# A change to a kernel

A Trainium2 kernel in raw Bass. Each change is traced through the code before it is run; then its result is given, and at the end why.

## The inputs

From the reference program:

~~~python
D_MODEL = 1024
BATCH = 1
SEQ = 512
DEPTH = 2
D_MIX = D_MODEL
MLA_HEADS = 4
MLA_NOPE = 128
MLA_ROPE = 64
MLA_V = 128
MLA_Q_RANK = 256
MLA_KV_RANK = 128
MLA_WIDTH = MLA_HEADS * MLA_V
ROPE_BASE = 10000.0
Q_BLOCK = 128
RWKV_WIDTH = D_MIX - MLA_WIDTH
RWKV_HEAD = 64
RWKV_HEADS = RWKV_WIDTH // RWKV_HEAD
DECAY_LORA = 64
AAA_LORA = 64
GATE_LORA = 128
GN_EPS = 64e-5
D_FF = 2816
CONV_W = 3
EPS = 1e-6
MLA_SIZES = (MLA_Q_RANK, MLA_KV_RANK, MLA_ROPE)
RWKV_SIZES = (RWKV_WIDTH, RWKV_WIDTH, RWKV_WIDTH, DECAY_LORA, DECAY_LORA, AAA_LORA, AAA_LORA, GATE_LORA)
MLA_IN = MLA_Q_RANK + MLA_KV_RANK + MLA_ROPE
RWKV_IN = 3 * RWKV_WIDTH + 2 * DECAY_LORA + 2 * AAA_LORA + GATE_LORA
D_IN = MLA_IN + RWKV_IN
kernel_name = 'hybrid_mla_rwkv7_convffn_adaln_encoder'
~~~

The reference program's inputs, by name, type and shape:

~~~text
x: float32 [1, 512, 1024]
c: float32 [1, 1024]
positions: int32 [1, 512]
ada_w: float32 [2, 1024, 6144]
ada_b: float32 [2, 6144]
w_in: float32 [2, 1024, 2368]
mla_q_norm: float32 [2, 256]
mla_w_uq: float32 [2, 256, 768]
mla_kv_norm: float32 [2, 128]
mla_w_ukv: float32 [2, 128, 1024]
mla_out_norm: float32 [2, 512]
rwkv_mu: float32 [2, 2, 1920]
rwkv_w0: float32 [2, 2, 512]
rwkv_w2: float32 [2, 2, 64, 512]
rwkv_a0: float32 [2, 2, 512]
rwkv_a2: float32 [2, 2, 64, 512]
rwkv_g2: float32 [2, 128, 512]
rwkv_k_k: float32 [2, 512]
rwkv_k_a: float32 [2, 512]
rwkv_r_k: float32 [2, 8, 64]
rwkv_gn_g: float32 [2, 512]
rwkv_gn_b: float32 [2, 512]
w_out: float32 [2, 1024, 1024]
ffn_w_up: float32 [2, 1024, 5632]
ffn_conv_w: float32 [2, 3, 2816]
ffn_conv_b: float32 [2, 2816]
ffn_w_down: float32 [2, 2816, 1024]
final_norm: float32 [1024]
~~~

## The kernel

This version passes the check below. Parts that the changes do not touch are left out, as marked.

~~~python
import numpy as np
import concourse.bass as bass
from concourse import mybir
from contextlib import ExitStack
F32 = mybir.dt.float32
F32R = mybir.dt.float32r
I32 = mybir.dt.int32
ALU = mybir.AluOpType
ACT = mybir.ActivationFunctionType
AX = mybir.AxisListType
P = 128
DM, SEQ, DEPTH = 1024, 512, 2
# ... lines 13 to 17 left out
RB = RW // P
C = 64
NCH = SEQ // C
# ... lines 21 to 26 left out
NPROJ = 19
NTILE = NPROJ + KD
# ... lines 29 to 42 left out
K_ID, K_ONE, K_BD, K_SWAP, K_CEN, K_GM, K_SCAN, K_FREQ, K_SIGN, K_EPS, K_GNEPS, K_KKEPS, K_HEAD, K_GAIN = (
# ... lines 44 to 47 left out
        self.sem, self.names, self.turn = sem, names, 0
# ... lines 49 to 54 left out
    def at(self, name, rnd):
        return (rnd + 1) * len(self.names) + (self.index[name] + 1)
    def before(self, name, rnd):
        return rnd * len(self.names) + (self.index[name] + 1)
def trunk(nc, x, c, pos, cst, prm, tiles, mlp, ada, mlaw, lora, out):
    ctx = ExitStack()
    with ctx:
# ... lines 62 to 67 left out
        def steps(name, names):
            return Steps(ctx.enter_context(nc.semaphore(name)), names)
# ... lines 70 to 82 left out
        Y, Y_R = two_names("y_mix", KD * SEQ)
        CST = sb("constants", NCST)
# ... lines 85 to 93 left out
        MIX, MIX_R = two_names("mixer_inputs", NF * SEQ)
# ... lines 95 to 97 left out
        PS = [ctx.enter_context(nc.psum_tensor(f"bank{i}", [P, 512], F32)) for i in range(3)]
# ... lines 99 to 103 left out
        yk = lambda k: Y[:, k * SEQ:(k + 1) * SEQ]
        at = lambda t, b: t[:, bass.ds(b * SEQ, SEQ)]
# ... lines 106 to 108 left out
        head_ones = CST[:, K_BD:K_BD + P]
# ... lines 110 to 122 left out
        R0, K0, V0, KK0, XW, XA, XG, LORA = 0, 4, 8, 12, 16, 17, 18, 19
        mix = lambda i: MIX[:, i * SEQ:(i + 1) * SEQ]
# ... lines 125 to 158 left out
        ZR = [[view(WORK, 2048 * p + 1024 * d, NCH, 2, C) for d in range(2)] for p in range(2)]
# ... lines 160 to 170 left out
        LW, AA, PI = [[WORK[:, o + 512 * d:o + 512 * d + 512] for d in range(2)] for o in (17952, 18976, 22048)]
        KDD = LW
# ... lines 173 to 177 left out
        SM = [view(RS, 256 + 128 * i, 2, C) for i in range(2)]
# ... lines 179 to 246 left out
        D2, H2 = range(2), range(2)
        ear_p = steps("ear_p", ["W0", "W1", "A0", "A1"])
        ear_a = steps("ear_a", ["W0", "W1", "l0", "l1", "A0", "A1"])
        pre_a = steps("pre_a", ["Pp0", "Pi0", "Pp1", "Pi1", "f0", "f1"])
        vr_a = steps("vr_a", ["vr"])
        pre_v = steps("pre_v", ["cw0", "cw1"] + [f"{n}{d}" for d in D2 for n in ("z", "zf", "r", "em", "bb", "b")]
                      + [f"{n}{d}" for d in D2 for n in ("kd", "k")])
        bon_v, bon_p = steps("bon_v", ["kbs", "kbr", "bon"]), steps("bon_p", ["BON"])
        tri_p, tri_a = steps("tri_p", ["B0", "B1"]), steps("tri_a", [f"B{d}{e}" for d in D2 for e in D2])
        inv_v = steps("inv_v", ["in", "half", "x1"] + [f"{n}{i}" for i in range(2, 8) for n in "mx"]
# ... lines 257 to 267 stand in the diff
        lane_v = sem("lane_v")
        up_p = steps("up_p", ["g0", "v0", "g1", "v1"])
# ... lines 270 to 281 left out
        def _(sp):
# ... lines 283 to 293 left out
            def load_tile(l, t):
                sp.wait_ge(tile_done.sem, l * NTILE + t + (3 + 1))
                sp.dma_start(ring[t % 3], tiles[l * NTILE + t + 3]).then_inc(ring_in[t % 3], 16)
# ... lines 297 to 307 left out
            for l in range(DEPTH):
# ... lines 309 to 323 left out
                for b in range(RB):
                    for i in range(3):
                        sp.wait_ge(tile_done.sem, l * NTILE + b * 3 + (7 + i + 4))
                        sp.dma_start(ring[(7 + i) % 3], tiles[l * NTILE + b * 3 + (7 + i + 3)]).then_inc(
# ... lines 328 to 341 left out
                    settle(sp, "sp")
                    sp.dma_start(X[:, :].rearrange("p (k t) -> p k t", k=KD), x).then_inc(x_again, 16)
# ... lines 344 to 355 stand in the diff
                    sp.dma_start(MW_IN[q], mlp[u]).then_inc(mlp_in[q], 16)
                def up_tiles(first, count, ada_too):
# ... lines 358 to 387 left out
            for s in range(3):
                sp.wait_ge(ring_in[s], 16 * (DEPTH * NTILE // 3 + 1))
# ... lines 390 to 396 left out
        def _(pe):
            credit(pe, [tile_done, nrm_p, sta_p, att_p, on_p, ear_p, bon_p, tri_p, lev_p, sc_p, tl_p, up_p, dnw_p, down_p])
            mm = pe.matmul
            pe.wait_ge(const_in, 16)
            def mm3(out, w_hi, w_lo, x_hi, x_lo, start, stop):
                mm(out, w_hi, x_hi, start=start, stop=False)
                mm(out, w_hi, x_lo, start=False, stop=False)
                return mm(out, w_lo, x_hi, start=False, stop=stop)
            def own(s, ins, name):
                ins.then_inc(s.sem, s.one(name))
            def rwkv_early(it, b, i):
                n, x = (("W", XW), ("A", XA))[i]
# ... lines 409 to 422 stand in the diff
                    for q in range(2):
                        for e in range(2):
                            rows = slice(64 * e, 64 * e + 64)
                            z = ZR[it % 2][d][rows, c, :, :].rearrange("p a t -> p (a t)")
                            last = mm(PS[5 + e][32 * q:32 * q + 32, c * C:(c + 1) * C],
                                      BK[it % 2][d][rows, c, 0, 32 * q:32 * q + 32], z[:, 32 * q:32 * q + 64], start=True, stop=True)
# ... lines 429 to 436 stand in the diff
                    pe.wait_ge(sc_a.sem, sc_a.at(f"SA{NCH - 1}", it - 1))
                    pe.wait_ge(tl_a.sem, tl_a.at("y", it - 1))
                for d in D2:
                    for m in range(16 * d, 16 * d + 16):
# ... lines 441 to 446 stand in the diff
                        m = 16 * d + i
                        ins = mm(PS[1 + d][64 * d + 32:64 * d + 64, i * 32:i * 32 + 32], LB[0:32, m, 32:64], X0T[0:32, m, :],
                                 start=True, stop=True)
                        if i == 15:
# ... lines 451 to 458 stand in the diff
                        for e in range(2):
                            m = mi(d, e, c)
                            ins = mm(PS[1 + e][64 * e:64 * e + 32, (d * NCH + c) * 32:(d * NCH + c) * 32 + 32], X0T[32:64, m, :],
# ... lines 462 to 469 stand in the diff
            def scan_gram(it, s):
                p = it % 2
                if s:
                    pe.wait_ge(sc_v.sem, sc_v.at(f"G{s - 1}", it))
                else:
                    pe.wait_ge(sc_v.sem, sc_v.before(f"G{NCH - 1}", it))
                    pe.wait_ge(pre_v.sem, pre_v.at("k1", it))
                for d in D2:
                    for e in range(2):
                        rows = slice(64 * e, 64 * e + 64)
                        last = mm(PS[3 + e][:, d * P:(d + 1) * P], BK[p][d][rows, s, :, :], ZR[p][d][rows, s, :, :], start=True, stop=True)
                own(sc_p, last, f"G{s}")
            def scan_tokens(it, b, s):
                p = it % 2
                if s:
                    pe.wait_ge(sc_a.sem, sc_a.at(f"T{s - 1}", it))
                else:
                    pe.wait_ge(sc_a.sem, sc_a.before(f"T{NCH - 1}", it))
                    pe.wait_ge(vr_a.sem, vr_a.at("vr", it))
                for d in D2:
                    pe.transpose(PS[7][:, d * P:(d + 1) * P], BK[p][d][:, s, :, :].rearrange("p a t -> p (a t)"), ident)
                o = (V0 + b) * SEQ + C * (s - 1)
                pe.transpose(PS[7][:, 2 * P:3 * P], MIX[:, o:o + P], ident)
                own(sc_p, pe.transpose(PS[7][:, 3 * P:4 * P], VBR[p][:, C * s:C * s + P], ident), f"K{s}")
            def scan_values(it, s):
                pe.wait_ge(sc_v.sem, sc_v.at(f"G{s}", it))
                pe.wait_ge(sc_a.sem, sc_a.at(f"T{s}", it))
                for d, e in pairs:
                    last = mm(corner(PS[0], d, e), GR[s % 3][:, e, d, 0:C], TV[s % 2][:, 1, d, e * C:(e + 1) * C],
                              start=(d == 0), stop=(s == 0), skip_group_check=True)
                own(sc_p, last, f"L{s}")
# ... lines 501 to 503 left out
            def scan_state(it, s):
                cur = SM[s % 2]
                pe.wait_ge(sc_v.sem, sc_v.at(f"S{s - 1}", it))
                for d, e in pairs:
                    rows = slice(64 * e, 64 * e + 64)
                    last = mm(corner(PS[0], d, e), ZR[it % 2][d][rows, s, 0, :], cur[rows, d, :], start=False, stop=True, skip_group_check=True)
                own(sc_p, last, f"R{s}")
                for d, e in pairs:
                    rows = slice(64 * e, 64 * e + 64)
                    mm(PS[2][rows, natural(s, d)], cur[rows, d, :], ZR[it % 2][d][rows, s, 1, :], start=False, stop=False, skip_group_check=True)
                if s < NCH - 1:
                    mm(PS[1][:, 2 * P:3 * P], ident, cur.rearrange("p d v -> p (d v)"), start=True, stop=False, skip_group_check=True)
            def scan_solve(it, s):
# ... lines 517 to 522 stand in the diff
                              skip_group_check=True)
                own(sc_p, last, f"SA{s}")
            def scan_update(it, s):
                pe.wait_ge(sc_a.sem, sc_a.at(f"SA{s}", it))
                t = TV[s % 2]
                if s < NCH - 1:
                    for d, e in pairs:
                        last = mm(corner(PS[1][:, 2 * P:3 * P], d, e), t[:, 0, d, e * C:(e + 1) * C], t[:, 1, d, e * C:(e + 1) * C],
                                  start=False, stop=True, skip_group_check=True)
                    own(sc_p, last, f"S{s}")
                if s == 0:
                    pe.wait_ge(tl_a.sem, tl_a.before("y", it))
# ... lines 535 to 538 left out
            def tail_centre(it):
                pe.wait_ge(tl_a.sem, tl_a.at("y", it))
                pe.wait_ge(tl_v.sem, tl_v.before("gt", it))
                own(tl_p, mm(PS[5][:, :], centre, YS, start=True, stop=True), "cen")
            def tail_variance(it):
                pe.wait_ge(tl_a.sem, tl_a.at("sq", it))
                own(tl_p, mm(PS[6][:, :], head_ones, YQ, start=True, stop=True), "GV")
            def tail_gate(it, b):
                pe.wait_ge(tl_a.sem, tl_a.at("ln", it))
                own(tl_p, mm(PS[6][:, :], l_rw[:, b, 2, :], mix(XG), start=True, stop=True), "gate")
            def rwkv_round(l, cur, nxt):
                it, new, old = l * RB + cur, l * RB + nxt, l * RB + cur - 1
                scan, build, trail, early = cur >= 0, nxt < RB, cur > 0, nxt + 1 < RB
                for s in range(NCH):
                    if scan:
                        if s:
                            scan_state(it, s)
# ... lines 556 to 595 stand in the diff
                mm(PS[7][:, :], ones, sq[k % 2], start=(k == 0), stop=(k == KD - 1)).then_inc(nrm_p.sem, nrm_p.one(f"sum{k}"))
            def norm_sums(n):
                for k in range(KD):
# ... lines 599 to 604 left out
            def project(l, t, bank, part):
                pe.wait_ge(spl_q.sem, l * NTILE + t + (1 + 3))
# ... lines 607 to 609 left out
            def out_start(l, m, first, last):
                if first == 0:
                    pe.wait_ge(spl_q.sem, l * NTILE + NPROJ + m + (1 + 3))
                pe.wait_ge(y_v.sem, y_v.at(f"y{last - 1}", l))
                products(NPROJ + m, OUT_BANK[m], yhk, ylk, first, last)
            for l in range(DEPTH):
                norm_sums(2 * l)
                pe.wait_ge(spl_q.sem, l * NTILE + 2 + 3)
# ... lines 618 to 625 left out
                for b in range(RB):
                    for i in range(3):
                        t, bank = 7 + i, 4 + i
                        pe.wait_ge(spl_q.sem, l * NTILE + b * 3 + (t + 1 + 3))
# ... lines 630 to 640 left out
                mm(PS[6][:, :], swap, RAW[:, 3, :], start=True, stop=True).then_inc(sta_p.sem, sta_p.one("perm"))
                for hp in range(HEADS // 2):
# ... lines 643 to 664 left out
                    mm(PS[7][:, :], swap, QPR, start=True, stop=True).then_inc(att_p.sem, att_p.one("perm"))
# ... lines 666 to 691 left out
                for i in range(4):
                    pe.wait_ge(on_a.sem, on_a.at(f"sq{i}", l))
                    mm(PS[6][:, :], ones, sq[i % 2], start=(i == 0), stop=(i == 3)).then_inc(on_p.sem, on_p.one(f"s{i}"))
# ... lines 695 to 702 left out
                old = l * RB + RB - 1
# ... lines 704 to 715 left out
                for m in range(2, KD):
                    pe.wait_ge(spl_q.sem, l * NTILE + NPROJ + m + (1 + 3))
# ... lines 718 to 766 left out
        def _(act):
# ... lines 768 to 779 left out
            def split_tile(l, t):
                act.wait_ge(ring_in[t % 3], (l * (NTILE // 3) + (t // 3 + 1)) * 16)
# ... lines 782 to 811 left out
            def own(s, ins, name):
                ins.then_inc(s.sem, s.one(name))
            def early_decay(it, b):
                act.wait_ge(bon_p.sem, bon_p.before("BON", it))
# ... lines 816 to 818 left out
            def early_shift(it):
                for d in D2:
                    act.wait_ge(ear_a.sem, ear_a.at(f"W{d}", it))
                    own(ear_a, F(LW[d], LW[d], ACT.Identity, bias=ones[:, 0:1]), f"l{d}")
            def early_rate(it, b):
                for d in D2:
                    act.wait_ge(ear_p.sem, ear_p.at(f"A{d}", it))
                    own(ear_a, F(AA[d], facing(PS[5 + d][:, :], d), ACT.Tanh, bias=col(DR, b + DRV["a0h"] + 4 * d), scale=0.5), f"A{d}")
            def grown(it, d):
                act.wait_ge(pre_v.sem, pre_v.at(f"cw{d}", it))
                own(pre_a, F(PP[d], CW[d], ACT.Exp, scale=DECAY / 2), f"Pp{d}")
            def shrunk(it, d):
                act.wait_ge(pre_v.sem, pre_v.at(f"cw{d}", it))
                own(pre_a, F(PI[d], CW[d], ACT.Exp, scale=-DECAY / 2), f"Pi{d}")
            def factor(it, b, d):
                act.wait_ge(ear_a.sem, ear_a.at("A1", it))
                own(pre_a, F(LW[d], AA[d], ACT.Identity, bias=col(DR, b + DRV["ka_c"]), scale=col(DR, b + DRV["ka_h"])), f"f{d}")
            def backward_values(it, b):
                act.wait_ge(sc_p.sem, sc_p.before(f"K{NCH - 1}", max(it - 1, 0)))
# ... lines 838 to 846 left out
            def inverse_rows(it):
                act.wait_ge(inv_v.sem, inv_v.at("in", it))
                own(inv_a, F(LL[upper, 512:1024].rearrange("p (a j) -> p a j", j=32)[:, :, 0:16],
                             LL[lower, 512:1024].rearrange("p (a j) -> p a j", j=32)[:, :, 0:16], ACT.Identity), "low")
            def inverse_second(it):
                act.wait_ge(inv_v.sem, inv_v.at("x8", it))
                own(inv_a, F(sixteen_of(lower, 528), sixteen_of(upper, 0), ACT.Identity), "x22")
                for name, half in (("ra", upper), ("rb", lower)):
                    own(inv_a, F(XR[half].rearrange("p (a j) -> p j a", a=16), sixteen_of(upper, 0), ACT.Identity), name)
# ... lines 856 to 883 stand in the diff
            def scan_state(it, s):
                act.wait_ge(sc_p.sem, sc_p.at(f"R{s}" if s else "L0", it))
                own(sc_a, F(RHS.rearrange("p d v -> p (d v)"), PS[0][:, 0:P], ACT.Identity), f"R{s}")
            def scan_solve(it, s):
                act.wait_ge(sc_p.sem, sc_p.at(f"SA{s}", it))
                for e in range(2):
                    rows = slice(64 * e, 64 * e + 64)
                    last = F(TV[s % 2][0:64, 1, :, e * C:(e + 1) * C], PS[1][rows, 0:P].rearrange("p (d v) -> p d v", d=2), ACT.Identity)
                own(sc_a, last, f"SA{s}")
# ... lines 893 to 896 left out
            def tail_square(it):
# ... lines 898 to 900 left out
                own(tl_a, F(mix(R0 + it % RB), PS[5][:, :], ACT.Identity), "cp")
            def y_head(l, k):
                F(yhk(k), yk(k), ACT.Identity).then_inc(y_a.sem, y_a.one(f"y{k}"))
            def tail_log(it):
                act.wait_ge(tl_p.sem, tl_p.at("GV", it))
                own(tl_a, F(YQ, PS[6][:, :], ACT.Ln, bias=k_gneps, scale=1.0 / 64), "ln")
            def tail_scale(it):
                act.wait_ge(tl_a.sem, tl_a.at("ln", it))
                own(tl_a, F(YQ, YQ, ACT.Exp, scale=-0.5), "rs")
            def rwkv_round(l, cur, nxt):
# ... lines 911 to 924 stand in the diff
                        tail_square(old)
                    if build and scan and s == 2:
                        backward_values(new, nxt)
                    if trail and s == 3:
                        tail_log(old)
                    if build and s == 4:
                        inverse_second(new)
                    if early and s == 5:
                        early_decay(new + 1, nxt + 1)
                    if trail and s == (6 if build else 4):
                        tail_scale(old)
# ... lines 936 to 942 stand in the diff
                        first = (0, 2, 5).index(s) * 2
                        y_head(l, first)
                        y_head(l, first + 1)
# ... lines 946 to 952 stand in the diff
            def scaled(bank, dst, j):
                return F(dst, PS[bank][:, :], ACT.Identity, scale=col(DR, DRV["mu_c"] + j))
            for l in range(DEPTH):
# ... lines 956 to 964 left out
                for j in range(4):
                    split_tile(l, j + 2)
                    act.wait_ge(tile_done.sem, l * NTILE + (j + 1 + 3))
# ... lines 968 to 970 left out
                for j, name in enumerate(("xw", "xa", "xg")):
                    split_tile(l, j + 6)
                    act.wait_ge(tile_done.sem, l * NTILE + (4 + j + 1 + 3))
                    scaled(4 + j, mix((XW, XA, XG)[j]), j).then_inc(in_a.sem, in_a.one(name))
                    if j == 1:
                        act.wait_ge(in_v.sem, in_v.at("xw2", l))
                        F(mix(XW), mix(XW), ACT.Tanh).then_inc(in_a.sem, in_a.one("txw"))
                    if j == 2:
                        act.wait_ge(in_v.sem, in_v.at("xg2", l))
                        F(mix(XG), mix(XG), ACT.Tanh, scale=0.5).then_inc(in_a.sem, in_a.one("txg"))
                for b in range(RB):
                    for i, name in enumerate("rkv"):
                        s = (9 + i) % 3
                        act.wait_ge(ring_in[s], (l * (NTILE // 3) + b + ((9 + i) // 3 + 1)) * 16)
                        F(ring_h[s], ring[s], ACT.Identity).then_inc(spl_a.sem, spl_a.one(f"t{s}"))
                        act.wait_ge(tile_done.sem, l * NTILE + b * 3 + (7 + i + 1 + 3))
# ... lines 987 to 1027 left out
                for i in range(4):
# ... lines 1029 to 1031 left out
                    F(sq[i % 2], yk(i), ACT.Square).then_inc(on_a.sem, on_a.one(f"sq{i}"))
                act.wait_ge(on_p.sem, on_p.at("s3", l))
                F(rs[0], PS[6][:, :], ACT.Ln, bias=k_eps, scale=1.0 / (HEADS * VD)).then_inc(on_a.sem, on_a.one("ln"))
                act.wait_ge(on_a.sem, on_a.at("ln", l))
                F(rs[1], rs[0], ACT.Exp, scale=-0.5).then_inc(on_a.sem, on_a.one("rs"))
                act.wait_ge(on_v.sem, on_v.at("y3", l))
# ... lines 1038 to 1044 stand in the diff
                    rwkv_round(l, cur, cur + 1)
                old = l * RB + RB - 1
                act.wait_ge(tl_v.sem, tl_v.at("gt", old - 1))
                y_head(l, KD - 2)
                tail_square(old)
                tail_log(old)
                tail_scale(old)
                act.wait_ge(tl_v.sem, tl_v.at("gt", old))
                y_head(l, KD - 1)
                for t in range(NPROJ + 2, NTILE):
# ... lines 1055 to 1057 left out
                def first_half():
                    act.wait_ge(tile_done.sem, (l + 1) * NTILE + 3)
# ... lines 1060 to 1095 left out
        def _(dve):
            credit(dve, [x_ready, ada_done, pro_v, nrm_v, lay_v, in_v, rkv_v, sta_v, att_v, on_v, pre_v, bon_v, inv_v, sc_v, tl_v, up_v, y_v, msp_v, act_v])
            TSC, TTT, STT = dve.tensor_scalar, dve.tensor_tensor, dve.scalar_tensor_tensor
# ... lines 1099 to 1161 left out
            def own(s, ins, name):
                ins.then_inc(s.sem, s.one(name))
            def decay_sum(it, d):
                dve.wait_ge(ear_a.sem, ear_a.at(f"l{d}", it))
                own(pre_v, dve.tensor_tensor_scan(CW[d], scan_mask, LW[d], 0.0, ALU.mult, ALU.add), f"cw{d}")
            def queries(it, b, d):
                Z, R = ZR[it % 2][d][:, :, 0, :], ZR[it % 2][d][:, :, 1, :]
                kk4, p4, r4 = chunks(facing(mix(KK0 + b), d)), chunks(PP[d]), chunks(mix(R0 + b))
                dve.wait_ge(pre_a.sem, pre_a.at(f"Pp{d}", it))
                own(pre_v, TTT(Z[:, :, 1:C], kk4[:, :, 1:C], p4[:, :, 0:C - 1], ALU.mult), f"z{d}")
                own(pre_v, dve.tensor_copy(Z[:, :, 0], kk4[:, :, 0]), f"zf{d}")
                if d == 0:
                    own(pre_v, TTT(R, r4, p4, ALU.mult), "r0")
                else:
                    own(pre_v, TTT(R, r4[:, ::-1, :], p4[:, :, ::-1], ALU.mult), "r1")
# ... lines 1177 to 1182 stand in the diff
                own(pre_v, STT(B, B, -0.5, chunks(PI[d]), ALU.mult, ALU.mult), f"b{d}")
            def keys(it, b, d):
                dve.wait_ge(pre_a.sem, pre_a.at(f"f{d}", it))
                own(pre_v, TTT(KDD[d], LW[d], facing(mix(K0 + b), d), ALU.mult), f"kd{d}")
                dve.wait_ge(pre_v.sem, pre_v.at(f"kd{d}", it))
                own(pre_v, TTT(BK[it % 2][d][:, :, 1, :], chunks(KDD[d]), chunks(PI[d]), ALU.mult), f"k{d}")
            def bonus(it, b):
                own(bon_v, TTT(KDD[0], KDD[0], KDD[1][:, ::-1], ALU.add), "kbs")
                dve.wait_ge(bon_v.sem, bon_v.at("kbs", it))
# ... lines 1192 to 1198 stand in the diff
            def square(t, o, rows, cols, half=slice(0, P)):
                return t[half, o:o + 32 * rows].rearrange("p (a r) -> p a r", r=32)[:, :, 0:cols]
            def cube(o, a, b, c):
                return LTMP[:, o:o + a * b * c].rearrange("p (a b c) -> p a b c", a=a, b=b)
            def products(tmp, rows, cols, a, c, j):
                return TTT(tmp, rows.unsqueeze(1).to_broadcast([P, c, a, j]), cols.unsqueeze(2).to_broadcast([P, c, a, j]), ALU.mult)
            def inverse_in(it):
                dve.wait_ge(tri_a.sem, tri_a.at("B11", it))
                settle(dve, "dve")
                own(inv_v, dve.transpose(LL[0:64, 0:1024].rearrange("p (t i) -> p t i", t=32), LB[0:64, :, 0:32].rearrange("p m t -> p t m")), "in")
            def inverse_half(it):
                dve.wait_ge(inv_v.sem, inv_v.at("in", it))
                own(inv_v, dve.tensor_copy(square(LL, 0, 16, 16, upper), square(LL, 528, 16, 16, lower)), "half")
            def inverse_8(it, first, last):
                if first == 1:
                    dve.wait_ge(inv_v.sem, inv_v.at("half", it))
                    own(inv_v, dve.tensor_copy(lanes(XL, 1, 1), lanes(LL, 32, 1)), "x1")
                for i in range(max(first, 2), last):
                    dve.wait_ge(inv_v.sem, inv_v.at(f"x{i - 1}", it))
# ... lines 1218 to 1221 left out
                    dve.wait_ge(inv_v.sem, inv_v.at(f"m{i}", it))
                    own(inv_v, dve.tensor_reduce(known[:, :, :, i], tmp, AX.X, ALU.add), f"x{i}")
            def inverse_16_first(it):
                dve.wait_ge(inv_v.sem, inv_v.at("x7", it))
                own(inv_v, products(cube(0, 8, 8, 8), square(LL, 256, 8, 8), square(XL, 0, 8, 8), 8, 8, 8), "m8")
                dve.wait_ge(inv_v.sem, inv_v.at("m8", it))
                own(inv_v, dve.tensor_reduce(LT[:, 0:64], LTMP[:, 0:512].rearrange("p (x j) -> p x j", j=8), AX.X, ALU.add), "t8")
            def inverse_16_second(it):
                own(inv_v, dve.tensor_copy(XC[:, 0:64].rearrange("p (a j) -> p a j", a=8), square(XL, 264, 8, 8).rearrange("p j a -> p a j")), "r8")
                dve.wait_ge(inv_v.sem, inv_v.at("r8", it))
                own(inv_v, products(cube(512, 8, 8, 8), XC[:, 0:64].rearrange("p (x j) -> p x j", j=8),
                                    LT[:, 0:64].rearrange("p (x j) -> p x j", j=8), 8, 8, 8), "n8")
            def inverse_16_end(it):
                dve.wait_ge(inv_v.sem, inv_v.at("n8", it))
                own(inv_v, dve.tensor_reduce(square(XL, 8, 8, 8), cube(512, 8, 8, 8), AX.X, ALU.add), "x8")
                dve.wait_ge(inv_v.sem, inv_v.at("x8", it))
# ... lines 1238 to 1240 left out
            def inverse_32_first(it):
                dve.wait_ge(inv_a.sem, inv_a.at("low", it))
                dve.wait_ge(inv_v.sem, inv_v.at("xb", it))
                own(inv_v, products(cube(0, 8, 16, 16), square(LL, 512, 16, 16), XC.rearrange("p (c j) -> p c j", c=8), 16, 8, 16), "m16")
            def inverse_32_mid(it):
                dve.wait_ge(inv_v.sem, inv_v.at("m16", it))
                own(inv_v, dve.tensor_reduce(t16, cube(0, 8, 16, 16), AX.X, ALU.add), "t16")
            def inverse_32_second(it):
                dve.wait_ge(inv_a.sem, inv_a.at("rb", it))
                dve.wait_ge(inv_v.sem, inv_v.at("t16", it))
# ... lines 1251 to 1253 left out
            def inverse_32_end(it):
                for h in range(2):
                    dve.wait_ge(inv_v.sem, inv_v.at(f"n16{h}", it))
                    own(inv_v, dve.tensor_reduce(square(XL, 16 + 8 * h, 8, 8), cube(512 * h, 8, 8, 8 + 8 * h), AX.X, ALU.add), f"x16{h}")
                dve.wait_ge(inv_v.sem, inv_v.at("x161", it))
                own(inv_v, dve.tensor_copy(square(XL, 272, 8, 16, lower), square(XL, 16, 8, 16, upper)), "join")
            def inverse_out(it):
                dve.wait_ge(lev_p.sem, lev_p.before("Z1", it))
                dve.wait_ge(lev_a.sem, lev_a.before("D1", it))
                dve.wait_ge(inv_v.sem, inv_v.at("join", it))
                settle(dve, "dve")
                own(inv_v, dve.transpose(XD[0:64].rearrange("p m t -> p t m"), XL[0:64, 0:1024].rearrange("p (c i) -> p i c", c=32)), "out")
            def diagonal(it, q):
                dve.wait_ge(inv_v.sem, inv_v.at("out", it))
                src = XD[32 * q:32 * q + 32].rearrange("p (d e c) t -> p e d c t", d=2, e=2)[:, 0]
                own(inv_v, dve.tensor_copy(XT[it % 2][32 * q:32 * q + 32, :, :, 32 * q:32 * q + 32], src), f"d{q}")
            def scan_ring(it, s):
                dve.wait_ge(sc_p.sem, sc_p.at(f"G{s}", it))
                own(sc_v, TTT(GR[s % 3].rearrange("p e d x -> p e (d x)"), PAIR[:, :, 0:256], gmask.unsqueeze(1).to_broadcast([P, 2, 256]), ALU.mult),
                    f"G{s}")
            def scan_state(it, s):
                dve.wait_ge(sc_p.sem, sc_p.at(f"S{s}", it))
                own(sc_v, TTT(SM[(s + 1) % 2], PS[1][:, 2 * P:3 * P].rearrange("p (d v) -> p d v", d=2),
                              EM[it % 2][:, :, s].unsqueeze(2).to_broadcast([P, 2, C]), ALU.mult), f"S{s}")
            def tail_norm(it, b):
                dve.wait_ge(tl_p.sem, tl_p.at("gate", it))
                dve.wait_ge(tl_a.sem, tl_a.at("rs", it))
                own(tl_v, STT(YQ, mix(R0 + b), col(PR, b + PRM["gn_g"]), YQ, ALU.mult, ALU.mult), "g1")
                dve.wait_ge(tl_v.sem, tl_v.at("g1", it))
                own(tl_v, STT(YQ, YQ, col(PR, b + PRM["gn_b"]), yk(4 + b), ALU.add, ALU.add), "g2")
                dve.wait_ge(tl_v.sem, tl_v.at("g2", it))
                own(tl_v, TTT(yk(4 + b), YQ, PS[6][:, :], ALU.mult), "gt")
# ... lines 1286 to 1295 stand in the diff
                for s in range(NCH):
                    if scan and s < NCH - 1:
                        scan_state(it, s)
                    if scan and s < NCH - 2:
# ... lines 1300 to 1309 stand in the diff
                            inverse_16_first(new)
                        if s == 3:
# ... lines 1312 to 1323 stand in the diff
                            inverse_32_end(new)
                            inverse_out(new)
                    if trail and not build:
# ... lines 1327 to 1329 left out
                        if s == 6:
                            y_rest(l, 4)
                            y_rest(l, 5)
                            tail_norm(old, cur - 1)
# ... lines 1334 to 1341 stand in the diff
                        queries(new + 1, nxt + 1, 0)
                        removals(new + 1, nxt + 1, 0)
                    for q in range(2):
                        diagonal(new, q)
                    if early:
# ... lines 1347 to 1354 stand in the diff
                    STT(hlk(k), hk(k), MOD[:, sh + k:sh + k + 1], plain(hhk(k)), ALU.add, ALU.subtract).then_inc(
                        nrm_v.sem, nrm_v.one(f"l{k}"))
# ... lines 1357 to 1362 left out
            def rest_mlp(l, u, q):
                dve.wait_ge(msp_a.sem, msp_a.at("h1", l * NMLP + u))
                TTT(MW_L[q][:, 1], MW_IN[q][:, 1], plain(MW_H[q][:, 1]), ALU.subtract).then_inc(msp_v.sem, msp_v.one("l1"))
# ... lines 1366 to 1369 left out
            for l in range(DEPTH):
# ... lines 1371 to 1389 left out
                for j, name in enumerate(("xw", "xa", "xg")):
                    dve.wait_ge(in_a.sem, in_a.at(name, l))
                    shift(4 + j, mix((XW, XA, XG)[j]), j, in_v, f"{name}1", f"{name}2", l).then_inc(in_v.sem, in_v.one(f"{name}2"))
# ... lines 1393 to 1397 left out
                TSC(mix(XG), mix(XG), 1.0, 0.5, ALU.add, ALU.mult).then_inc(in_v.sem, in_v.one("sxg"))
# ... lines 1399 to 1411 left out
                for b in range(RB):
                    TSC(mix(KK0 + b), mix(K0 + b), PR[:, PRM["k_k"] + b:PRM["k_k"] + b + 1], None, ALU.mult).then_inc(
                        sta_v.sem, sta_v.one(f"kk{b}"))
                dve.wait_ge(sta_p.sem, sta_p.at("perm", l))
                TTT(KT1, RAW[:, 3, :], cos, ALU.mult).then_inc(sta_v.sem, sta_v.one("kp1"))
                TTT(KT2, PS[6][:, :], sin, ALU.mult).then_inc(sta_v.sem, sta_v.one("kp2"))
                dve.wait_ge(sta_v.sem, sta_v.at("kp2", l))
                TTT(KT1, KT1, KT2, ALU.add).then_inc(sta_v.sem, sta_v.one("kp3"))
# ... lines 1420 to 1429 left out
                for b in range(RB):
                    dve.wait_ge(sta_a.sem, sta_a.at(f"rs{2 + b}", l))
                    TTT(mix(KK0 + b), mix(KK0 + b), LOGS[2 + b], ALU.mult).then_inc(sta_v.sem, sta_v.one(f"kkn{b}"))
                for hp in range(HEADS // 2):
# ... lines 1434 to 1444 left out
                    TTT(KT1, QPR, cos, ALU.mult).then_inc(att_v.sem, att_v.one("rp1"))
                    TTT(KT2, PS[7][:, :], sin, ALU.mult).then_inc(att_v.sem, att_v.one("rp2"))
                    dve.wait_ge(att_v.sem, att_v.at("rp2", it))
                    TTT(QPE, KT1, KT2, ALU.add).then_inc(att_v.sem, att_v.one("rp3"))
# ... lines 1449 to 1470 left out
                for i in range(4):
                    STT(yk(i), yk(i), PR[:, PRM["out_gain"] + i:PRM["out_gain"] + i + 1], rs[1], ALU.mult, ALU.mult).then_inc(
# ... lines 1473 to 1477 left out
                lay(TTT(MOD[:, 16:40], MODR[:, 16:40], PR[:, 16:40], ALU.add), "modB")
                lay(TSC(MOD[:, 32:40], MOD[:, 32:40], 1.0, None, ALU.add), "modB1")
                for d in D2:
                    decay_sum(l * RB, d)
# ... lines 1482 to 1488 stand in the diff
                y_rest(l, KD - 1)
                if l == 0:
                    dve.wait_ge(x_again, 16)
                for m in range(KD):
                    dve.wait_ge(tile_done.sem, l * NTILE + (NPROJ + m + 1 + 3))
# ... lines 1494 to 1525 left out
                def rest_acts(w, q):
                    for j in range(2):
                        block, rest = (t[:, bass.ds(w * (2 * SEQ) + j * SEQ, SEQ)] for t in (MIX, MIX_R))
                        dve.wait_ge(act_a.sem, act_a.at(f"h{j}", l * NDN + w))
                        TTT(rest, block, plain(ACT_H[q][:, j, :]), ALU.subtract).then_inc(act_v.sem, act_v.one(f"l{j}"))
# ... lines 1531 to 1652 left out
~~~

## The check

Each version is built for the chip and then run in the instruction-level simulator with its race detector on. The run must end, and the outputs must be finite and agree with the reference within bounds. A version can fail by a data race, a semaphore race, a deadlock, NaN or inf, wrong values, a read of memory that it has not written, or a refusal by the build. The simulator fills memory that was never written with NaN and refuses most reads of bytes that still belong to an earlier tile.

## Change 1, to the kernel above

~~~diff
--- before.py
+++ after.py
@@ -257,11 +257,11 @@
                       + ["m8", "t8", "r8", "n8", "x8", "xa", "xb", "m16", "t16", "n160", "n161", "x160", "x161", "join", "out", "d0", "d1"])
         inv_a = steps("inv_a", ["low", "x22", "ra", "rb"])
         lev_p = steps("lev_p", ["X0", "X1", "T0", "T1", "Z0", "Z1"])
-        lev_a = steps("lev_a", ["X0", "X1", "T0", "T1", "D0", "Z0", "Z1", "D1"])
+        lev_a = steps("lev_a", ["X0", "X1", "D0", "D1", "T0", "T1", "Z0", "Z1"])
         sc_p = steps("sc_p", ["G0", "K0", "G1", "L0", "K1"] + [n for s in range(NCH) for n in ([f"R{s}"] if s else []) + [f"SA{s}"]
-                     + ([f"G{s + 2}"] if s < NCH - 2 else []) + ([f"L{s + 1}", f"S{s}"] if s < NCH - 1 else [])
+                     + ([f"G{s + 2}"] if s < NCH - 2 else []) + (["S0", "L1"] if s == 0 else [f"L{s + 1}", f"S{s}"] if s < NCH - 1 else [])
                      + ([f"K{s + 2}"] if s < NCH - 2 else [])] + ["Y"])
-        sc_a = steps("sc_a", ["T0"] + [n for s in range(NCH) for n in [f"R{s}"] + ([f"T{s + 1}"] if s < NCH - 1 else []) + [f"SA{s}"]])
+        sc_a = steps("sc_a", ["T0", "R0", "SA0", "T1"] + [n for s in range(1, NCH) for n in [f"R{s}"] + ([f"T{s + 1}"] if s < NCH - 1 else []) + [f"SA{s}"]])
         sc_v = steps("sc_v", ["G0", "G1"] + [n for s in range(NCH - 1) for n in [f"S{s}"] + ([f"G{s + 2}"] if s < NCH - 2 else [])])
         tl_p, tl_a = steps("tl_p", ["cen", "GV", "gate"]), steps("tl_a", ["y", "sq", "cp", "ln", "rs"])
         tl_v = steps("tl_v", ["g1", "g2", "gt"])
@@ -344,12 +344,14 @@
                 sp.wait_ge(up_v.sem, up_v.before("a1", l * (NF // 2)))
                 sp.dma_start(l_rw, lora[l]).then_inc(lora_in, 16)
                 sp.wait_ge(tl_v.sem, tl_v.at("gt", l * RB + RB - 1))
+                for t in range(NPROJ, NPROJ + 2):
+                    load_tile(l, t)
                 for q in range(2):
                     sp.dma_start(MW_IN[q], mlp[l * NMLP + q]).then_inc(mlp_in[q], 16)
+                for t in range(NPROJ + 2, NTILE - 3):
+                    load_tile(l, t)
                 if l + 1 < DEPTH:
                     load_ada(0)
-                for t in range(NPROJ, NTILE - 3):
-                    load_tile(l, t)
                 for t in range(NTILE - 3, NTILE):
                     load_tile(l, t)
                 def load_mlp(u, q):
@@ -409,14 +411,14 @@
                 for d in D2:
                     if i == 1:
                         pe.wait_ge(ear_a.sem, ear_a.at(f"W{d}", it))
+                    if i == 1 and d == 1 and it % RB >= 3:
+                        pe.wait_ge(tl_v.sem, tl_v.at("gt", it - 3))
                     rows = slice(64 * d, 64 * d + 64)
                     own(ear_p, mm(PS[5 + d][:, :], l_rw[rows, b, i, :], mix(x)[rows, :], start=True, stop=True), f"{n}{d}")
             def rwkv_triangle(it, d):
                 pe.wait_ge(pre_v.sem, pre_v.at(f"b{d}", it))
                 if d == 0:
                     pe.wait_ge(ear_a.sem, ear_a.at("A1", it))
-                if d == 0 and it % RB >= 3:
-                    pe.wait_ge(tl_v.sem, tl_v.at("gt", it - 3))
                 for c in range(NCH):
                     if c == 0 and d == 1:
                         pe.wait_ge(tri_a.sem, tri_a.at("B01", it))
@@ -429,8 +431,10 @@
                 own(tri_p, last, f"B{d}")
             def rwkv_bonus(it):
                 pe.wait_ge(bon_v.sem, bon_v.at("kbr", it))
-                pe.wait_ge(tri_a.sem, tri_a.at("B11", it))
-                own(bon_p, mm(PS[6][:, :], head_ones, KDD[0], start=True, stop=True), "BON")
+                pe.wait_ge(tri_a.sem, tri_a.at("B10", it))
+                if it % RB >= 2:
+                    pe.wait_ge(tl_a.sem, tl_a.at("cp", it - 2))
+                own(bon_p, mm(PS[5][:, :], head_ones, KDD[0], start=True, stop=True), "BON")
             def rwkv_level(it, b, scan, early):
                 pe.wait_ge(inv_v.sem, inv_v.at("out", it))
                 if scan:
@@ -441,6 +445,7 @@
                         last = pe.transpose(PS[1 + d][0:32, (m % 16) * 32:(m % 16) * 32 + 32], XD[0:32, m, :], ident[0:32, 0:32])
                     own(lev_p, last, f"X{d}")
                 scan_gram(it, 1)
+                scan_values(it, 0)
                 pe.wait_ge(lev_a.sem, lev_a.at("X1", it))
                 for i in range(16):
                     for d in D2:
@@ -451,8 +456,6 @@
                             own(lev_p, ins, f"T{d}")
                 if early:
                     rwkv_triangle(it + 1, 0)
-                scan_values(it, 0)
-                scan_tokens(it, b, 1)
                 pe.wait_ge(lev_a.sem, lev_a.at("T1", it))
                 for d in D2:
                     for c in range(NCH):
@@ -462,8 +465,7 @@
                                      XD[32:64, m, :], start=True, stop=True)
                             if d == 1 and c == NCH - 1:
                                 own(lev_p, ins, f"Z{e}")
-                if early:
-                    rwkv_triangle(it + 1, 1)
+                scan_tokens(it, b, 1)
             pairs = [(d, e) for d in D2 for e in range(2)]
             def corner(t, d, e):
                 return t[64 * e:64 * e + 64, d * C:(d + 1) * C]
@@ -517,6 +519,7 @@
                 pe.wait_ge(sc_a.sem, sc_a.at(f"R{s}", it))
                 if s == 0:
                     pe.wait_ge(inv_v.sem, inv_v.at("d1", it))
+                    pe.wait_ge(lev_a.sem, lev_a.at("Z1", it))
                 for d, e in pairs:
                     rows = slice(64 * e, 64 * e + 64)
                     last = mm(corner(PS[1], d, e), XT[it % 2][rows, d, s, :], RHS[rows, d, :], start=(s in (0, NCH - 1) and d == 0), stop=True,
@@ -556,40 +559,44 @@
                         scan_solve(it, s)
                         if s < NCH - 2:
                             scan_gram(it, s + 2)
-                        if s < NCH - 1:
+                        if 0 < s < NCH - 1:
                             scan_values(it, s + 1)
+                        if s == 0 and build:
+                            rwkv_triangle(new, 1)
                         last = scan_update(it, s)
+                        if s == 0:
+                            scan_values(it, 1)
                         if s < NCH - 2:
                             scan_tokens(it, cur, s + 2)
                     if trail and s == 0:
                         if build:
                             pe.wait_ge(tri_a.sem, tri_a.at("B10", new))
                         tail_centre(old)
-                    if build and s == 0:
-                        rwkv_bonus(new)
                     if trail and s == 2:
                         if build:
-                            pe.wait_ge(bon_v.sem, bon_v.at("bon", new))
+                            pe.wait_ge(tri_a.sem, tri_a.at("B11", new))
                         tail_variance(old)
-                    if trail and not build and s == 4:
-                        tail_gate(old, cur - 1)
+                    if build and s == 3:
+                        rwkv_bonus(new)
                     if early and s == 4:
+                        pe.wait_ge(bon_v.sem, bon_v.at("bon", new))
                         if trail:
                             pe.wait_ge(tl_a.sem, tl_a.at("ln", old))
                         else:
-                            pe.wait_ge(bon_v.sem, bon_v.at("bon", new))
+                            pe.wait_ge(tri_a.sem, tri_a.at("B11", new))
                         rwkv_early(new + 1, nxt + 1, 0)
-                    if early and s == 6:
-                        rwkv_early(new + 1, nxt + 1, 1)
+                    if trail and s == (6 if build else 4):
+                        if early:
+                            pe.wait_ge(ear_a.sem, ear_a.at("W1", new + 1))
+                        tail_gate(old, cur - 1)
                 if scan:
                     own(sc_p, last, "Y")
                 if build:
                     scan_gram(new, 0)
+                    if early:
+                        rwkv_early(new + 1, nxt + 1, 1)
+                    pe.wait_ge(inv_v.sem, inv_v.at("x161", new))
                     scan_tokens(new, nxt, 0)
-                    if trail:
-                        if early:
-                            pe.wait_ge(ear_a.sem, ear_a.at("A1", new + 1))
-                        tail_gate(old, cur - 1)
                     rwkv_level(new, nxt, scan, early)
             def norm_sum(n, k):
                 pe.wait_ge(nrm_a.sem, nrm_a.at(f"sq{k}", n))
@@ -856,28 +863,23 @@
             def diagonal(it, q):
                 src = XD[32 * q:32 * q + 32].rearrange("p (d e c) t -> p e d c t", d=2, e=2)[:, 1]
                 own(lev_a, F(XT[it % 2][64 + 32 * q:96 + 32 * q, :, :, 32 * q:32 * q + 32], src, ACT.Identity), f"D{q}")
-            def factors(it, b):
-                for d in D2:
-                    grown(it, d)
-                    shrunk(it, d)
-                for d in D2:
-                    factor(it, b, d)
             def level(it, early):
                 sixteen = lambda ap: ap.rearrange("p (a b) -> p a b", a=16)
                 for d in D2:
                     act.wait_ge(lev_p.sem, lev_p.at(f"X{d}", it))
                     own(lev_a, F(X0T[0:32, 16 * d:16 * d + 16, :], sixteen(PS[1 + d][0:32, :]), ACT.Identity), f"X{d}")
+                for q in range(2):
+                    diagonal(it, q)
                 for d in D2:
                     act.wait_ge(lev_p.sem, lev_p.at(f"T{d}", it))
                     own(lev_a, F(X0T[32:64, 16 * d:16 * d + 16, :], sixteen(PS[1 + d][64 * d + 32:64 * d + 64, :]), ACT.Identity), f"T{d}")
-                diagonal(it, 0)
+                scan_state(it, 0)
                 if early:
                     triangle(it + 1, 0)
                 for e in range(2):
                     act.wait_ge(lev_p.sem, lev_p.at(f"Z{e}", it))
                     rows = slice(64 * e, 64 * e + 32)
                     own(lev_a, F(XT[it % 2][rows, :, :, 32:64], PS[1 + e][rows, :].rearrange("p (d c t) -> p d c t", d=2, c=NCH), ACT.Identity), f"Z{e}")
-                diagonal(it, 1)
             def scan_ring(it, s):
                 act.wait_ge(sc_p.sem, sc_p.at(f"K{s}", it))
                 own(sc_a, F(TV[s % 2].rearrange("p u d x -> p (u d x)"), PS[7][:, :], ACT.Identity), f"T{s}")
@@ -911,14 +913,16 @@
                 it, new, old = l * RB + cur, l * RB + nxt, l * RB + cur - 1
                 scan, build, trail, early = cur >= 0, nxt < RB, cur > 0, nxt + 1 < RB
                 for s in range(NCH):
-                    if scan:
+                    if scan and s:
                         scan_state(it, s)
                         if s < NCH - 1:
                             scan_ring(it, s + 1)
+                    if scan:
+                        scan_solve(it, s)
+                    if scan and s == 0:
+                        scan_ring(it, 1)
                     if build and s == 0:
                         triangle(new, 1)
-                    if scan:
-                        scan_solve(it, s)
                     if build and s == 1:
                         inverse_rows(new)
                     if trail and s == 1:
@@ -936,7 +940,8 @@
                     if early and s == 6:
                         early_shift(new + 1)
                     if early and s == 7:
-                        early_rate(new + 1, nxt + 1)
+                        grown(new + 1, 0)
+                        shrunk(new + 1, 0)
                     if not build and s in (0, 2, 5):
                         if s == 5:
                             act.wait_ge(tl_v.sem, tl_v.at("gt", old - 1))
@@ -946,7 +951,11 @@
                 if scan:
                     tail_take(it)
                 if early:
-                    factors(new + 1, nxt + 1)
+                    grown(new + 1, 1)
+                    shrunk(new + 1, 1)
+                    early_rate(new + 1, nxt + 1)
+                    for d in D2:
+                        factor(new + 1, nxt + 1, d)
                 if build:
                     scan_ring(new, 0)
                     level(new, early)
@@ -1038,7 +1047,11 @@
                 early_decay(l * RB, 0)
                 early_shift(l * RB)
                 early_rate(l * RB, 0)
-                factors(l * RB, 0)
+                for d in D2:
+                    grown(l * RB, d)
+                    shrunk(l * RB, d)
+                for d in D2:
+                    factor(l * RB, 0, d)
                 backward_values(l * RB, 0)
                 triangle(l * RB, 0)
                 for cur in range(-1, RB):
@@ -1177,6 +1190,7 @@
                 own(pre_v, dve.tensor_copy(EM[it % 2][:, d, :], p4[:, :, C - 1]), f"em{d}")
             def removals(it, b, d):
                 B = BK[it % 2][d][:, :, 0, :]
+                dve.wait_ge(ear_a.sem, ear_a.at(f"A{d}", it))
                 own(pre_v, STT(B, chunks(AA[d]), 1.0, chunks(facing(mix(KK0 + b), d)), ALU.add, ALU.mult), f"bb{d}")
                 dve.wait_ge(pre_v.sem, pre_v.at(f"bb{d}", it))
                 dve.wait_ge(pre_a.sem, pre_a.at(f"Pi{d}", it))
@@ -1192,7 +1206,7 @@
                 own(bon_v, STT(KDD[0], KDD[0], col(DR, b + DRV["r_kh"]), mix(R0 + b), ALU.mult, ALU.mult), "kbr")
             def bonus_end(it, b):
                 dve.wait_ge(bon_p.sem, bon_p.at("BON", it))
-                own(bon_v, TTT(yk(4 + b), PS[6][:, :], mix(V0 + b), ALU.mult), "bon")
+                own(bon_v, TTT(yk(4 + b), PS[5][:, :], mix(V0 + b), ALU.mult), "bon")
             lower, upper = slice(0, 64), slice(64, 128)
             def lanes(t, o, n):
                 return t[:, 0:528].rearrange("p (b x) -> p b x", x=264)[:, :, o:o + n]
@@ -1286,10 +1300,6 @@
             def y_rest(l, k):
                 dve.wait_ge(y_a.sem, y_a.at(f"y{k}", l))
                 TTT(ylk(k), yk(k), plain(yhk(k)), ALU.subtract).then_inc(y_v.sem, y_v.one(f"y{k}"))
-            def front_sums(it, b):
-                for d in D2:
-                    keys(it, b, d)
-                bonus(it, b)
             def rwkv_round(l, cur, nxt):
                 it, new, old = l * RB + cur, l * RB + nxt, l * RB + cur - 1
                 scan, build, trail, early = cur >= 0, nxt < RB, cur > 0, nxt + 1 < RB
@@ -1300,10 +1310,15 @@
                         scan_ring(it, s + 2)
                     if build:
                         if s == 0:
+                            if scan:
+                                keys(new, nxt, 0)
                             inverse_in(new)
                             inverse_half(new)
+                            if scan:
+                                keys(new, nxt, 1)
                         if s == 1:
-                            bonus_end(new, nxt)
+                            if scan:
+                                bonus(new, nxt)
                             inverse_8(new, 1, 5)
                         if s == 2:
                             inverse_8(new, 5, 8)
@@ -1312,12 +1327,15 @@
                             inverse_16_second(new)
                             inverse_16_end(new)
                         if s == 4:
+                            bonus_end(new, nxt)
                             inverse_32_first(new)
                         if s == 5:
                             inverse_32_mid(new)
                         if s == 6:
                             inverse_32_second(new)
                         if s == 7:
+                            if trail:
+                                tail_norm(old, cur - 1)
                             if early:
                                 for d in D2:
                                     decay_sum(new + 1, d)
@@ -1334,8 +1352,6 @@
                             y_rest(l, KD - 2)
                 if build:
                     scan_ring(new, 0)
-                    if trail:
-                        tail_norm(old, cur - 1)
                     if early:
                         if scan:
                             dve.wait_ge(sc_p.sem, sc_p.at("Y", it))
@@ -1347,8 +1363,6 @@
                         queries(new + 1, nxt + 1, 1)
                         removals(new + 1, nxt + 1, 1)
                     scan_ring(new, 1)
-                    if early:
-                        front_sums(new + 1, nxt + 1)
             def norm_rows(n, sc, sh):
                 def rest(k):
                     dve.wait_ge(nrm_a.sem, nrm_a.at(f"h{k}", n))
@@ -1482,7 +1496,9 @@
                 for d in D2:
                     queries(l * RB, 0, d)
                     removals(l * RB, 0, d)
-                front_sums(l * RB, 0)
+                for d in D2:
+                    keys(l * RB, 0, d)
+                bonus(l * RB, 0)
                 for cur in range(-1, RB):
                     rwkv_round(l, cur, cur + 1)
                 tail_norm(l * RB + RB - 1, RB - 1)
~~~

### Trace

1. Hunks in order.
- Step lists: `lev_a` moves D0, D1 ahead of T0; `sc_p` swaps S0 and L1 at s=0; `sc_a` begins T0, R0, SA0, T1.
- SP: tile loads 19 and 20 go before the `MW_IN` DMAs, 21 to 23 after them, then `load_ada(0)`.
- PE early/triangle: the `gt` wait moves from triangle to `rwkv_early` (i=1, d=1). Bonus moves from PS[6] to PS[5].
- PE level: `scan_values(0)` moves up (PS[0]), triangle(it+1,1) leaves (PS[5], PS[6]), K1 goes last. `scan_solve` gains a Z1 wait.
- PE round: triangle(new,1) at s=0, L1 after S0, bonus at s=3, gate at s=6, early A after G0, K0 after `x161`.
- ACT: diagonals earlier, R0 inside level, T1 after SA0, Pp0/Pi0 at s=7, rates after the loop.
- DVE: `removals` waits A, bonus reads PS[5], keys at s=0, bonus at s=1, `bon` at s=4, `tail_norm` at s=7.

2. Do the step names still match the increments? PE for one block: G0, K0, G1, L0, K1; then s=0 gives SA0, G2, S0, L1, K2; s=1 gives R1, SA1, G3, L2, S1, K3; s=6 gives R6, SA6, L7, S6; s=7 gives R7, SA7, Y. This is the new `sc_p`. ACT gives T0, R0 in level, then SA0, T1, then R1, T2, SA1, and R7, SA7 last. This is the new `sc_a`. `level` emits X0, X1, D0, D1, T0, T1, Z0, Z1. `pre_a` is Pp0, Pi0 at s=7, then Pp1, Pi1, f0, f1. `pre_v` ends kd0, k0, kd1, k1, with the inverse work between on another semaphore. `ear_a` stays W, l, A; `bon_v` stays kbs, kbr, bon. All agree.

3. Is a triangle missing at cur=-1? The new call is under `if scan`, so block 0 gets no call there. Earlier, level called `rwkv_triangle(it + 1, 1)` only for later blocks, so block 0's two came from the omitted prologue, which the diff leaves alone. Blocks 1 to 3 get d=0 in the previous level and d=1 at s=0 (cur 0 to 2). ACT calls `triangle(new, 1)` once per build round. One each.

4. PS[5], middle round cur=1 (it=1, new=2, old=0). Triangle(2,0) was read by B00; triangle(2,1) waits B01. `tail_centre(0)` waits B10. The bonus waits `tl_a.at("cp", 0)`, the last PS[5] read of `tail_square`. `rwkv_early(3,0)` waits `bon` of 2. A0 waits W0. Triangle(3,0) waits A1, after A0 on ACT. Closed.

5. PS[6], same round: triangle reads end at B11, which `tail_variance` waits; W1 waits `ln`; gate waits W1; A1's matmul waits `tl_v.at("gt", 3-3)`, which is old; triangle(3,0) waits A1. In cur=0 there is no trail, and early waits B11 directly. The moved `gt` wait therefore sits at the first overwriter of the gate.

6. Last build round cur=2 has no early, so nobody on PE waits `bon` of block 3. At cur=3 `tail_centre(2)` overwrites PS[5]. Is the read by `bonus_end(3)` ordered? That read is issued at s=4; `tail_norm(1)` at s=7 increments gt, which `tail_centre(2)` awaits through `tl_v.before("gt", 2)`. Both are on VectorE, which the Trainium skill calls strict FIFO, yet issue alone is not completion. `inverse_out` also calls `settle(dve, "dve")` after the read, and PE waits `out` in level; settle's body is left out. The `g1` → `g2` → `gt` chain also holds two further semaphore waits after the read. No plain overlap: the read stands before `tail_norm(1)` on the same engine, and `tail_centre(2)` awaits the increment of its `gt`, which fires at completion.

7. PS[0] and TV. L0 waits G0 and T0. T0 is issued by ACT before level and needs only K0, so L0 gets its input. R0 waits L0; RHS was last read by SA7 of the prior block, earlier on PE than L0. SA0 writes TV[0][0:64,1] after R0, hence after L0 read it. L1 uses TV[1]: T1 waits K1, which follows Y on PE, so the old readers are gone. L1 clears PS[0] bits with `start=(d == 0)` only after R0 was read, since T1 follows R0 in `sc_a`. `scan_state(it,1)` then adds on. Good.

8. PS[1] and PS[2]. R0 now precedes the Z reads on ACT, so R0 no longer protects PS[1]. The added `pe.wait_ge(lev_a.sem, lev_a.at("Z1", it))` does. PS[2] is written by `scan_update`, after SA0, which follows Z1 on ACT. XT is complete at D0, D1, Z1 plus d1. D writes rows 64:96 with cols 0:32 and rows 96:128 with cols 32:64, disjoint from Z's rows 0:32 and 64:96 with cols 32:64. D reads XD after `lev_p` X1, itself after `out`. `inverse_out` waits `before("D1")`: the last ACT reader of XD is D1, and Z1 on `lev_p` covers PE.

9. Deadlock at the round's end. PE: Y, G0, A0/A1 (needs W1 and gt of old), then `x161`, K0. DVE at s=7: `tail_norm(old)` needs gate (PE s=6) and rs (ACT s=6); then cw, `inverse_32_end`, `out`, G0. ACT at s=7: SA7, then Pp0/Pi0 needing cw0; then y, Pp1/Pi1, rates, factors, T0. DVE then needs Pp0 and A0 for block new+1, both ahead of T0. Triangle(new+1,0) waits b0, which depends on nothing later. G1 waits G0; DVE issues `scan_ring(new, 1)` after removals, and G1 on PE precedes L0. No cycle.

10. Deadlock mid-round. PE s=0: triangle(new,1) needs b1 and B01, both from the previous tail; S0 needs SA0; L1 needs T1, which ACT issues before its `triangle(new, 1)`. PE s=3 needs kbr (DVE s=1) and cp (ACT s=1). PE s=4 needs bon: DVE's S4 and G6 are issued earlier in PE's s=4. Gate at s=6 needs W1 from ACT s=5. No cycle.

11. WORK lifetimes. `early_decay` at s=5 overwrites LW (KDD) after `bon_p.before("BON", it)`, so after new's bonus matmul. PI is rewritten at s=7 after cw0 of new+1, whose count exceeds k1 of new. AA is rewritten after cw1, beyond bb of new. Factor overwrites LW after cw1 read it. `removals` now waits A{d}, needed because rates follow Pp. `scan_gram(new,0)` waits k1, so K0 sees keys. Could PP or PI alias inverse scratch still live at s=7? The inverse views' offsets are left out; the printed offsets (LW 17952, AA 18976, PI 22048) do not show an overlap.

12. GR: G3 goes to GR[0] after PE's s=1 work, past L0 and update 0; G2's slot was last read at s=5 of the prior block. L1 reads GR[1] before G4 exists. Closed.

13. SP: tiles 22 and 23 are loaded after tiles 19 and 20 are done; those need y only, not `MW_IN`. Tiles 22 to 26 still arrive in order, and `load_ada(0)` precedes the last three loads, whose tiles belong to the next layer. Its own waits are left out; moving it later withholds nothing that the printed output projection needs.

14. Weighing: step orders, banks and waits close. The riskiest new access is the bonus in PS[5], closed by the `cp` wait before it and `bon` or the later gt after it. Residual risk is step 6's unnamed `bon` order and the hidden scratch offsets of step 11. The forecast is a pass.

Verdict before the run: it passes the check (chance of passing: 80 in 100).

### Result

The version passed the check. It also gave the right result on a Trainium2 chip.

## Why change 1 passed

A near version failed with a data race:

~~~text
RaceCondition: Single-core race (core 0)
READ(work) without proper synchronization with prior op WRITE(work) which is Activation instruction #159, but this READ is only synchronized with Activation instructions through #155.
Prior Instruction I-7928 : ACT Activation wait:S[ear_p]>=11 out=[dt.float32@work_set+18976:[[24224, 128], [1, 512]]] in=[dt.float32@bank5_set:[[512, 128], [1, 512]], dt.float32@derived_set+9:[[43, 128], [1, 1]], 0.5, 0] func=ActivationFunctionType.Tanh  update:S[ear_a]++1
[cut]
~~~

From that version to this one:

~~~diff
--- before.py
+++ after.py
@@ -1191,4 +1191,5 @@
             def removals(it, b, d):
                 B = BK[it % 2][d][:, :, 0, :]
+                dve.wait_ge(ear_a.sem, ear_a.at(f"A{d}", it))
                 own(pre_v, STT(B, chunks(AA[d]), 1.0, chunks(facing(mix(KK0 + b), d)), ALU.add, ALU.mult), f"bb{d}")
                 dve.wait_ge(pre_v.sem, pre_v.at(f"bb{d}", it))
~~~

The easiest place to break is the read of `AA[d]` in `removals`. Before the change ACT ran `early_rate` and then `factors`. The wait in `queries` on `pre_a.at(f"Pp{d}", it)` therefore also covered the earlier Tanh that writes `AA[d]`. Change 1 issues `grown` and `shrunk` first, so Pp no longer implies A. The added `dve.wait_ge(ear_a.sem, ear_a.at(f"A{d}", it))` restores the order. The later wait on Pi cannot, because it stands after the `bb` read and Pi also precedes A.

The near version lacks only that line. Its message names a write to work+18976, which is `AA[0]`, from bank5 by Tanh. The wait `ear_p>=11` equals (1+1)*4+3, so this is A0 of round 1. In the `cur = -1` round ACT issues Pp0, Pi0, Pp1, Pi1, A0. With A0 as #159, Pp0 is #155, exactly where the reader's synchronization ends. The reader is likely `bb0`, as the message does not name it.

The deciding rule is the Trainium skill's (architecture overview): engines run in parallel and synchronize only through semaphores. The message shows that the detector applies it. Whether the near version goes wrong on a chip is not run.

The trace in hindsight. The forecast was right. Step 11 decided it: "`removals` now waits A{d}, needed because rates follow Pp" is the real cause, although step 14 ranked the bonus in PS[5] as riskier. Step 6 rested partly on the left-out body of `settle`, step 11 on left-out scratch offsets, and step 13 on left-out `load_ada` waits. The pass shows that the detector found none of these to be a fault in the simulated run, and the chip gave the right result in its run; neither names the line that orders the `bon` read before `tail_centre(2)`.

To carry over. When instructions on one engine are reordered, check each reader on another engine that waited on a later one of them: it may have relied on that wait to cover an earlier write, as `removals` relied on Pp for `AA[d]`.
